# A change to a kernel

A Trainium2 kernel in raw Bass. Each change is traced through the code before it is run; then its result is given, and at the end why.

## The inputs

From the reference program:

~~~python
D_MODEL = 1024
BATCH = 1
SEQ = 512
DEPTH = 2
HG_HEADS = 4
HG_DIM = 128
HG_WIDTH = HG_HEADS * HG_DIM
HG_CHUNK = 64
NSA_HEADS = 8
NSA_KV_HEADS = 2
NSA_GROUP = NSA_HEADS // NSA_KV_HEADS
NSA_DIM = 64
NSA_WIDTH = NSA_HEADS * NSA_DIM
NSA_KV_WIDTH = NSA_KV_HEADS * NSA_DIM
CMP_LEN = 32
CMP_STRIDE = 16
CMP_HIDDEN = 256
SLC_LEN = 64
SLC_TOP = 16
SLC_QBLOCK = 32
WINDOW = 512
SWA_QBLOCK = 128
N_BRANCH = 3
MIX_WIDTH = HG_WIDTH + NSA_WIDTH
D_FF = ((8 * D_MODEL + 3 * 256 - 1) // (3 * 256)) * 256
ROPE_THETA = 10000.0
RMS_EPS = 1e-6
NEG = -1e30
FORCED_SCORE = 1e9
IN_SPLITS = (HG_WIDTH, HG_WIDTH, HG_WIDTH, HG_WIDTH, NSA_WIDTH,
             NSA_KV_WIDTH, NSA_KV_WIDTH, NSA_KV_WIDTH, NSA_KV_WIDTH, NSA_KV_WIDTH, NSA_KV_WIDTH,
             NSA_HEADS * N_BRANCH)
IN_WIDTH = sum(IN_SPLITS)
IN_SPLIT_POINTS = tuple(int(v) for v in np.cumsum(IN_SPLITS)[:-1])
DEPTH_2 = 1
HEAD_DIM = 64
FOX_HEADS = 8
FOX_WIDTH = FOX_HEADS * HEAD_DIM
DIFF_HEADS = 4
def setup_inputs(seed=0):
    out = dict(first_inputs(seed))
    for name, value in second_inputs(seed + 1).items():
        if name != "x":
            out[name + "_2"] = value
    return out
def setup_inputs(seed=0):
    import zlib
    import numpy as np
    out = dict(_drawn_inputs(seed))
    spreads = {}
    factors = {'hg_lb_logits': 5.621,
     'q_gain': 4.261,
     'k_gain': 4.115,
     'cmp_pe_k': 3.168,
     'g_mix_2': 3.455,
     'b_fgate_2': 4.58,
     'lambda_q2_2': 3.255,
     'lambda_k2_2': 8.0,
     'g_diff_sub_2': 7.875,
     'g_cross_2': 8.0,
     'g_mem_2': 8.0,
     'g_ffn_2': 2.915,
     'b_group_2': 8.0,
     'b_expert_2': 8.0,
     'g_final_2': 2.757}
    for name, (base, spread) in spreads.items():
        noise = np.random.default_rng([zlib.crc32(name.encode()), seed]).standard_normal(out[name].shape)
        drawn = base * np.exp(spread * noise) if base else spread * noise
        out[name] = __import__('jax').numpy.asarray(drawn.astype(out[name].dtype))
    for name, factor in factors.items():
        out[name] = (out[name] * factor).astype(out[name].dtype)
    return out
~~~

## The kernel

This version passes the check below. Parts that the changes do not touch are left out, as marked.

~~~python
from contextlib import ExitStack
import numpy as np
import concourse.bass as bass
from concourse import mybir
F32 = mybir.dt.float32
F32R = mybir.dt.float32r
BF16 = mybir.dt.bfloat16
I32 = mybir.dt.int32
ALU = mybir.AluOpType
ACT = mybir.ActivationFunctionType
AX = mybir.AxisListType
P = 128
T = 512
D = 1024
KO = D // P
QT = T // P
# ... lines 17 to 22 left out
MEM = 256
# ... lines 24 to 54 left out
EV = dict(
# ... lines 56 to 62 left out
    f=4, ln=4, kd=4, kqexp=4, ediff=4, eexp=4, e=4, gram=16, at=16, qk=4,
# ... lines 64 to 67 left out
    ket=3, kec=3, osum=4, oc=4, ds=3, s=3,
# ... lines 69 to 75 left out
def build(nc, ring_w, xT_in, cols_in, misc_in, tabs_in, masks_in, par_in, sel_in, pos_in, memT_in, gfin_in,
          w_gate, w_up, w_down, hm_dram, y_dram, out):
    ctx = ExitStack()
    with ctx:
        def sb(name, shape, dt=F32):
            return ctx.enter_context(nc.sbuf_tensor(name, shape, dt))
        PS = ctx.enter_context(nc.psum_tensor("PS", [P, 8, 512], F32))
# ... lines 83 to 101 left out
        mats = sb("mats", [P, 5 * P + 1])
# ... lines 103 to 108 left out
        ones_d, ones_h, ones_64, rotm, ident = (mats[:, i * P:i * P + P] for i in range(5))
        valid0 = mats[:, 5 * P:5 * P + 1]
# ... lines 111 to 150 left out
        sqe = at_(0, KO, T)
# ... lines 152 to 155 left out
        msq = at_(16384, KO, MEM)
        merged = sga[:, 0:8, :]
        weight = dict(G=(arena[:, 8192:12288], arena[:, 0:4096]), U=(arena[:, 12288:16384], arena[:, 4096:8192]),
                      D=(arena[:, 16384:20480], xraw[:, KO * T:]))
# ... lines 160 to 168 left out
        memn = sb("memn", [P, KO, MEM])
# ... lines 170 to 186 left out
        PT8 = [sq2[:, u // 2, MEM * (u % 2):MEM * (u % 2) + MEM] for u in range(4)]
        Pr6 = (rrs[:, 0, :], rrs[:, 1, :], lnb, ftmp[:, 0, :], ftmp[:, 1, :], qgn[:, 0, :])
        Pr6c = Pr6[:4] + (ftmp[:, 1, 0:MEM], ftmp[:, 1, MEM:2 * MEM])
# ... lines 190 to 200 left out
        sems = {k: ctx.enter_context(nc.semaphore(k)) for k in EV}
# ... lines 202 to 216 left out
        ckT = ekb[:, 1, :].rearrange("p (a b) -> p a b", b=MEM)
        cvt = ekb[:, 2, :].rearrange("p (a b) -> p a b", b=MEM)
# ... lines 219 to 277 left out
        def nth(name, l, n):
            return l * EV[name] + (n + CREDIT.get(name, 0))
        NSA_BANKS = (0, 1, 7)
        NSA_QT = 18
        def nsa_items():
            items = []
            for qt in range(QT):
                q = slice(qt * P, qt * P + P)
                n = P * (qt + 1)
                bank = 5 + (qt + 1) % 2
                for br in range(2):
                    for h in (0, 4, 1, 5, 2, 6, 3, 7):
# ... lines 290 to 292 left out
                        pv = [(PS[64 * g:64 * g + 64, bank, P * j:P * j + P],
# ... lines 294 to 297 left out
                    for g in range(2):
# ... lines 299 to 302 left out
                        pv = [(PS[64 * g:64 * g + 64, bank, P * j:P * j + P], VC[:, g, j, :], 0) for j in range(4)]
# ... lines 304 to 332 left out
        def cross_pairs(m0, turn, scaled):
            pairs = []
            for m in range(8):
                qt, i = m // 2, m % 2
                its = []
                for c in range(2):
                    half = slice(64 * c, 64 * c + 64)
                    its.append(dict(k=2 * (m0 + m) + c, sc=[(0, MEM, cqT[half, i, qt * P:qt * P + P], ckT[half, i, :])]))
                pairs.append(dict(m=m0 + m, qt=qt, n=MEM, nb=2, fox=True, i=i, its=its,
# ... lines 342 to 347 left out
        TURN_PAIR = [p["m"] for p in BL2 + CROSS for _ in p["turns"]]
# ... lines 349 to 369 left out
        done = slice(0, (QT - 1) * P)
        y_mix = [(fq if j < 4 else dq)[:, j % 4, done] for j in range(8)]
# ... lines 372 to 374 left out
        def _(sp):
# ... lines 376 to 379 left out
            sp.dma_start(mats[:, :], tabs_in[:, 2 * T:2 * T + 5 * P + 1]).then_inc(s_mats, 16)
# ... lines 381 to 450 left out
        def _(pool):
            def split(base, t, second=None):
                pool.wait_ge(slot[t % RING], base * (16 // RING) + 16 * (t // RING + 1))
                hi = whi[:, t % 2, :] if second is None else second
                if second is None:
# ... lines 456 to 480 left out
            with pool.Fori(0, DEPTH) as l:
                base = l * T_LAYER
                for t in range(T_FFI):
                    for j, at in enumerate(DECAYED_AT):
                        if at == t:
# ... lines 486 to 559 left out
        def _(act_e):
# ... lines 561 to 565 left out
            def norm_rstd(l, n, hn, m, mem=False, sqe=sqe):
                ln_exp_tables()
                w = MEM if mem else T
                for c in range(KO):
                    if hn is not None:
                        act_e.wait_ge(sems["h"], nth("h", l, 8 * hn + c + 1 - 8))
                    if not mem:
                        nc.scalar.activation(sqe[:, c, :], xT[:, c, :], ACT.Square).then_inc(sems["sq"], 1)
# ... lines 574 to 578 left out
                if m is not None:
# ... lines 580 to 625 left out
            def step(l, kind, i):
# ... lines 627 to 706 left out
                elif kind == "ket":
                    act_e.wait_ge(sems["ket"], nth("ket", l, i + 1))
                    nc.scalar.activation(keT[:, i, :, :], PS[:, 5 - i % 2, :].rearrange("p (a b) -> p a b", b=P),
                                         ACT.Identity).then_inc(sems["kec"], 1)
# ... lines 711 to 741 left out
            def step2(kind, i):
                l = DEPTH
                if kind == "norm":
                    norm_rstd(l, *NORMS2[i], mem=i == 1, sqe=xn if i == 3 else sqe)
# ... lines 746 to 802 left out
            def attend_nsa(l):
                ln_exp_tables()
                for s in range(len(NSA) + NSA_V + 1):
# ... lines 806 to 830 left out
                    if qt is not None:
# ... lines 832 to 851 left out
            def attend_block2(l):
                ln_exp_tables()
                for m in range(len(BL2) + B2_V):
# ... lines 855 to 865 left out
                    for c in late_chunks(m):
# ... lines 867 to 870 left out
                        nc.scalar.activation(xh[:, c, done], y_mix[c], ACT.Identity).then_inc(sems["yh"], 1)
# ... lines 872 to 890 left out
                    if len(BL2) <= m < len(BL2) + 2:
                        i = 32 + m - len(BL2)
                        act_e.wait_ge(sems["tile"], nth("tile", l, tile2_of(i) + 1))
                        nc.scalar.activation(ckT[:, i - 32, :], PS[:, (2, 7)[i % 2], 0:MEM], ACT.Identity
# ... lines 895 to 898 left out
                for st in range(2):
                    nc.scalar.activation(cvt[:, st, :], PS[:, (2, 7)[st], 0:MEM], ACT.Identity).then_inc(sems["cv"], 1)
# ... lines 901 to 956 left out
            def y_a(i, u, bank=5):
                act_e.wait_ge(MS["useD"], lin(i, u, 2, 2))
                act_e.wait_ge(MS["yd"][(u - 2) % 2], dma_of(i, u - 2))
                nc.scalar.activation(ysb[u % 2][0:TB, 0:T], PS[0:TB, bank, :], ACT.Identity).then_inc(MS["yea"], 1)
# ... lines 961 to 982 left out
        def _(v):
# ... lines 984 to 992 left out
            def stream(l, k, tile, value, buf=None):
                buf = k % 2 if buf is None else buf
# ... lines 995 to 999 left out
            def step(l, kind, i):
# ... lines 1001 to 1052 left out
                elif kind == "gram":
# ... lines 1054 to 1063 left out
                    nc.vector.tensor_copy(AT0[64:P, i, :], AT[64:P, i, :]).then_inc(sems["at"], 1)
                    v.wait_ge(sems["at"], nth("at", l, i + 1))
# ... lines 1066 to 1190 left out
            def step2(kind, i):
                l = DEPTH
                if kind == "norm" and i < 3:
                    n = NORMS2[i][0]
                    v.wait_ge(sems["rstd"], nth("rstd", l, n + 1))
                    for c in range(KO):
                        g = (M_MIX, M_MEM, M_CROSS, M_FFN)[i] + c
                        buf, src, w = (xr, xT, T) if i in (0, 2) else (memn, memn, MEM) if i == 1 else (xn, xT, T)
# ... lines 1199 to 1294 left out
                elif kind == "kouter":
# ... lines 1296 to 1298 left out
                    residual(l, lambda l, c: chunk_done(l, 7 * i, (B_WO + 8, B_CO + 2)[i], c), sums=(l, 2 + i, 1 + i), squares=xn if i else sqe)
            def add_squares(l, n, j, c, sqe=sqe):
                v.wait_ge(sems["sq"], nth("sq", l, 8 * n + c + 1))
                ins = nc.vector.tensor_tensor(sqe[:, 0, :], sqe[:, 0, :], sqe[:, c, :], ALU.add)
# ... lines 1303 to 1317 left out
            def residual(l, done_wait, late=None, sums=None, squares=sqe):
# ... lines 1319 to 1333 left out
            def add_part(l, c, bank):
# ... lines 1335 to 1338 left out
                nc.vector.tensor_tensor(xT[:, c, :], xT[:, c, :], PS[:, bank, :], ALU.add).then_inc(sems["wadd"], 1)
# ... lines 1340 to 1356 left out
            def attend_nsa(l):
                for s in range(len(NSA) + NSA_V + 2):
# ... lines 1359 to 1397 left out
                    if c is not None:
# ... lines 1399 to 1407 left out
                    if qt is not None:
# ... lines 1409 to 1437 left out
            def attend_block2(l):
                for m in range(len(BL2) + B2_V + 1):
# ... lines 1440 to 1463 left out
                    for c in late_chunks(m):
                        v.wait_ge(sems["yh"], nth("yh", l, c + 1))
                        nc.vector.tensor_tensor(xl[:, c, done], y_mix[c], xh[:, c, done], ALU.subtract
# ... lines 1467 to 1546 left out
            _, ovc, incl, ovs, addr = (rt[:, 80 + 32 * j:112 + 32 * j] for j in range(5))
# ... lines 1548 to 1730 left out
                v.wait_ge(MS["th"], lin(i, u, 1, 0))
                tt(hid_tok, sil, PS[TB:P, 3, :], ALU.mult).then_inc(MS["hm"], 1)
            def hidden_turned(i, u):
                v.wait_ge(MS["th"], lin(i, u, 1, 1))
                v.wait_ge(MS["useD"], lin(i, u, 2, -2))
                nc.vector.tensor_copy(hT[u % 2], PS[:, 4, 0:4 * TB].rearrange("p (a b) -> p a b", b=TB)
                                      ).then_inc(MS["hc"], 1)
            def xgt_v(i, u):
                v.wait_ge(MS["xt"], lin(i, u, 1, 1))
                v.wait_ge(MS["gm"], lin(i, u, 2, -2))
                tt(xgT[u % 2], turned_x[:, :, 0:TB], gain8.unsqueeze(2).broadcast_to([P, KO, TB]), ALU.mult
                   ).then_inc(MS["xea"], 1)
            def y_v(i, u, bank=6):
                v.wait_ge(MS["useD"], lin(i, u, 2, 2))
                v.wait_ge(MS["yd"][(u - 2) % 2], dma_of(i, u - 2))
                nc.vector.tensor_copy(ysb[u % 2][0:TB, T:D], PS[TB:2 * TB, bank, :]).then_inc(MS["yev"], 1)
            def moe_v(i, u, prev, next_):
                if prev:
                    hidden_turned(i, u - 1)
                hidden(i, u)
                xgt_v(i, u + 1)
                if not next_:
                    hidden_turned(i, u)
                if prev:
                    y_v(i, u - 1)
            xgt_v(0, 0)
            blocks(v, moe_v, 0, NEXP, late_tables)
            y_v(NEXP // 2 - 1, 1, 3)
            with overflow(v):
                blocks(v, moe_v, NEXP, NEXP + OVB)
                y_v((NEXP + OVB) // 2 - 1, 1, 3)
            def scaled(qt):
                v.wait_ge(MS["fs"], qt + 1)
                nc.vector.scalar_tensor_tensor(out=yg[2 * qt], in0=yg[2 * qt], scalar=small[:, 8 + qt:9 + qt],
                                               in1=gfin, op0=ALU.mult, op1=ALU.mult).then_inc(MS["ff"], 1)
            v.wait_ge(MS["te"], 16)
            v.wait_ge(MS["gf"], 16)
            for qt in range(QT):
                v.wait_ge(MS["yg"][qt], 32)
                y1, y2 = yg[2 * qt], yg[2 * qt + 1]
                nc.vector.scalar_tensor_tensor(out=y1, in0=y1, scalar=wts[:, 0, qt:qt + 1], in1=xtok[:, qt, :],
                                                     op0=ALU.mult, op1=ALU.add).then_inc(v_ch, 1)
                v.wait_ge(v_ch, v_step())
                nc.vector.scalar_tensor_tensor(out=y1, in0=y2, scalar=wts[:, 1, qt:qt + 1], in1=y1,
                                               op0=ALU.mult, op1=ALU.add).then_inc(MS["fa"], 1)
                if qt:
                    scaled(qt - 1)
            scaled(QT - 1)
        @block.tensor
        def _(pe):
            mm = nc.tensor.matmul
            def mm3(out, a, b, start, stop, skip_group_check=False):
# ... lines 1783 to 1788 stand in the diff
                if wait is None:
                    for c in range(KO):
                        ins = mm3(out, weights(t, slice(c * P, c * P + P)), (xh[:, c, :], xl[:, c, :]),
                                  start=(c == 0), stop=(c == 7))
                    return ins
                for c in range(KO):
                    pe.wait_ge(sems["xh"], nth("xh", l, wait + c + 1))
                    for w in weights(t, slice(c * P, c * P + P)):
                        mm(out, w, xh[:, c, :], start=(c == 0 and w.name == whi.name), stop=False)
                for c in range(KO):
                    pe.wait_ge(sems["xn"], nth("xn", l, (wait if wait_low is None else wait_low) + c + 1))
                    ins = mm(out, whi[:, t % 2, c * P:c * P + P], xl[:, c, :], start=False, stop=(c == 7))
                return ins
# ... lines 1802 to 1812 stand in the diff
                        ko = 2 * i + k
                        for st in range(4):
                            ins = mm3(PS[:, 2 + st, :], [x[:, ko, st * P:st * P + P] for x in (xh, xl)],
                                      weights(T_HI + i, slice(k * T, k * T + T)), start=(ko == 0), stop=(ko == 7))
                    ins.then_inc(sems["tile"], 1)
                elif kind == "v":
                    if i == 0:
                        pe.wait_ge(sems["vh"], nth("vh", l, 2))
                    pe.wait_ge(sems["split"], nth("split", l, T_V + i + 1))
                    for k in range(4):
                        ko = 4 * i + k
                        for st in range(4):
                            a = [x[:, ko, st * P:st * P + P] for x in (xh, xl)]
                            b = weights(T_V + i, slice(k * 256, k * 256 + 256))
                            for j, (x, w) in enumerate(((a[0], b[0]), (a[0], b[1]), (a[1], b[0]))):
                                ins = mm(PS[:, 2 + st // 2, 256 * (st % 2):256 * (st % 2) + 256], x, w,
                                         start=(ko == 0 and j == 0 and st % 2 == 0), stop=(ko == 7 and j == 2),
                                         skip_group_check=True)
# ... lines 1831 to 1841 stand in the diff
                        for hb, t in enumerate((first, second)):
                            a, x = (E[:, j + 1, t], E[:, j + 1, t]) if j < LEVELS - 1 else (kT[:, h, t], qT[:, h, t])
                            ins = mm(PS[64 * hb:64 * hb + 64, b, 64 * j:64 * j + 64], a, x, start=True, stop=True)
# ... lines 1845 to 1850 stand in the diff
                        pe.wait_ge(sems["kce"], nth("kce", l, 1))
                    pe.wait_ge(sems["rrstd"], nth("rrstd", l, i))
                    dst = PS[:, 6, 0:n] if i < 6 else PS[:, 5, 256:256 + n]
                    mm(dst, ones_64, sq2[:, i % 2, 0:n], start=True, stop=True).then_inc(sems["stat"], 1)
                elif kind == "rr":
                    n = T if i < 6 else CMP_N
                    pe.wait_ge(sems["qn"], nth("qn", l, i + 1))
                    pe.wait_ge(sems["rope"], nth("rope", l, i))
                    dst = PS[:, 7, 0:n] if i < 6 else PS[:, 5, 384:384 + n]
                    mm(dst, rotm, qnb[:, i % 2, 0:n], start=True, stop=True).then_inc(sems["rot"], 1)
                elif kind == "gatem":
                    pe.wait_ge(sems["evac"], nth("evac", l, 19))
                    for c in range(KO):
                        ins = mm3(PS[:, 0, :], [wsm[:, j, 24 * c:24 * c + P] for j in range(2)],
                                  (xh[:, c, :], xl[:, c, :]), start=(c == 0), stop=(c == 7))
                    ins.then_inc(sems["gatem"], 1)
                elif kind == "gatet":
                    pe.wait_ge(sems["gate"], nth("gate", l, 1))
                    for qt in range(QT):
                        ins = nc.tensor.transpose(PS[:, 0, qt * P:qt * P + P], ftmp[:, 0, qt * P:qt * P + P], ident)
                    ins.then_inc(sems["gatet"], 1)
                elif kind == "cmpt":
                    if i == 0:
                        pe.wait_ge(sems["evac"], nth("evac", l, 20))
                    elif i == 4:
                        pe.wait_ge(sems["gates"], nth("gates", l, 1))
                    kv, q = i // 4, i % 4
                    if q == 0:
                        pe.wait_ge(sems["dbuild"], nth("dbuild", l, kv + 1))
                    pe.wait_ge(sems["split"], nth("split", l, T_CMP + i + 1))
                    for pr in range(4 * q, 4 * q + 4):
                        part, j = pr // 8, pr % 8
                        rhs = DB[:, kv, part, :, :].rearrange("p g (s j) -> p g s j", j=8)[
                            :, :, part:part + CMP_N, j]
                        for hc in range(2):
                            of = 2 * CMP_N * hc
                            w = (pr % 4) * 256 + hc * P
                            ins = mm(PS[:, 1 - kv, of:of + 2 * CMP_N], ring[:, (T_CMP + i) % RING, w:w + P],
# ... lines 1889 to 1894 stand in the diff
                    w2k, w2v = misc[:, 192:320], misc[:, 320:448]
                    for g in range(2):
                        for hc in range(2):
                            ins = mm(PS[64 * g:64 * g + 64, 1, 0:CMP_N], w2k[:, 64 * hc:64 * hc + 64],
                                     hid[:, 0, hc, CMP_N * g:CMP_N * g + CMP_N], start=(hc == 0), stop=(hc == 1))
                    ins.then_inc(sems["kc"], 1)
                    for j in range(4):
                        for g in range(2):
                            for hc in range(2):
                                ins = mm(PS[32 * j:32 * j + CMP_N, 6, P + 64 * g:P + 64 * g + 64],
                                         hid[:, 1, hc, CMP_N * g:CMP_N * g + CMP_N], w2v[:, 64 * hc:64 * hc + 64],
                                         start=(hc == 0), stop=(hc == 1))
                    ins.then_inc(sems["vc"], 1)
                elif kind == "ket":
                    if i == 0:
                        pe.wait_ge(sems["qk"], nth("qk", l, 4))
                        pe.wait_ge(sems["vh"], nth("vh", l, 4))
                    if i == 2:
                        pe.wait_ge(sems["kec"], nth("kec", l, 1))
                    for h in range(4):
                        ins = nc.tensor.transpose(PS[:, 5 - i % 2, h * P:h * P + P], kT[:, h, i * P:i * P + P], ident)
# ... lines 1916 to 1924 stand in the diff
                        pe.wait_ge(sems["oc"], nth("oc", l, i - 1))
                    if i < 3:
                        pe.wait_ge(sems["kec"], nth("kec", l, i + 1))
                        for h in range(4):
                            ins = mm(PS[:, 5, h * P:h * P + P], keT[:, i, h, :], Vh[:, i, h * P:h * P + P],
                                     start=True, stop=True)
                        ins.then_inc(sems["ds"], 1)
                    for h in range(4):
                        ins = mm(PS[:, 6 + i % 2, h * P:h * P + 64], Vh[0:64, i, h * P:h * P + P], AT[0:64, 4 * h + i, :],
                                 start=(h == 0), stop=(i == 0), skip_group_check=True)
                    for h in range(4):
                        o = PS[:, 6 + i % 2, h * P:h * P + P]
                        ins = mm(o[:, 64:P], Vh[:, i, h * P:h * P + P], AT0[:, 4 * h + i, :], start=False, stop=(i == 0),
                                 skip_group_check=True)
                        if i:
                            ins = mm(o, Sst[:, h, :], qT[:, h, i * P:i * P + P], start=False, stop=True,
                                     skip_group_check=True)
                    ins.then_inc(sems["osum"], 1)
                elif kind == "hn":
                    pe.wait_ge(sems["hsq"], nth("hsq", l, i + 1))
                    if i == 0:
                        pe.wait_ge(sems["vn"], nth("vn", l, 2))
                    if i >= 2:
                        pe.wait_ge(sems["hrs"], nth("hrs", l, i - 1))
                    mm(PS[:, 2 + i % 2, :], ones_h, sq2[:, i % 2, :], start=True, stop=True).then_inc(sems["hst"], 1)
                elif kind == "attention":
                    pe.wait_ge(s_tab, 32)
                    pe.wait_ge(sems["s"], nth("s", l, 3))
                    pe.wait_ge(sems["oc"], nth("oc", l, 4))
                    attend_nsa(l)
                elif kind == "wout":
                    for k in range(4):
                        out_part(l, 7, k, 7)
                    pe.wait_ge(sems["pt"], nth("pt", l, EV["pt"]))
                    pe.wait_ge(sems["wadd"], nth("wadd", l, 6))
                    pe.wait_ge(sems["ofree"], nth("ofree", l, 4))
                    for c in range(KO):
                        for j in range(4):
                            mix_part(l, c, j)
                elif kind == "ffn":
                    for u in range(4):
                        pe.wait_ge(sems["split"], nth("split", l, T_FFI + u + 1))
                        feature_major(l, PS[:, u, :], T_FFI + u, 8 if u == 0 else None).then_inc(sems["tile"], 1)
                        if u == 2:
                            pe.wait_ge(sems["sqadd"], nth("sqadd", l, 2))
                            mm(PS[:, 4, :], ones_d, sq8[:, 0, :], start=True, stop=True).then_inc(sems["sqsum"], 1)
                    with pe.Fori(1, FFC // 2) as j:
                        for u in range(4):
                            t = T_FFI + u
                            pe.wait_ge(sems["split"], l * T_LAYER + j * 4 + (t + 1))
                            if u % 2 == 0:
                                pe.wait_ge(sems["act"], l * FFC + j * 2 + (u // 2 + 1))
                            feature_major(l, PS[:, u, :], t, None).then_inc(sems["tile"], 1)
                    kouter(l, T_FFO, T_FFO, 0, True, False, (4, 5, 6, 7))
                    pe.wait_ge(sems["act"], nth("act", l, FFC - 1))
                    kouter(l, None, T_FFO, 0, True, False, (0, 1))
                    pe.wait_ge(sems["act"], nth("act", l, FFC))
                    kouter(l, None, T_FFO, 0, True, False, (2, 3)).then_inc(sems["tile"], 1)
                    with pe.Fori(0, 4) as j:
                        for u in range(4):
                            t = T_FFO + 1 + u
                            pe.wait_ge(sems["split"], l * T_LAYER + j * 4 + (t + 1))
                            pe.wait_ge(sems["xs"], l * EV["xs"] + j * 4 + (2 + u))
                            kouter(l, None, t, 1 + u, False, False)
# ... lines 1989 to 1995 stand in the diff
                    if i == 1:
                        pe.wait_ge(sems["act_once"], ONCE["fls"])
                        pe.wait_ge(sems["sq"], nth("sq", l, 16))
                        for c in range(KO):
# ... lines 2000 to 2008 stand in the diff
                                  ).then_inc(sems["tile"], 1)
                elif kind == "flog":
                    for c in range(KO):
                        ins = mm3(PS[:, 6, :], [wsm[:, j, 8 * c:8 * c + P] for j in range(2)],
                                  (xh[:, c, :], xl[:, c, :]), start=(c == 0), stop=(c == 7))
                    ins.then_inc(sems["fl"], 1)
                elif kind == "tok":
                    t0, nt, _, sem = TOK2[i]
                    if i == 1:
                        pe.wait_ge(sems["fv"], nth("fv", 0, 4))
                    for q in range(nt):
                        pe.wait_ge(sems["split"], nth("split", l, t0 + q + 1))
                        for k in range(2):
                            ko = 2 * q + k
                            for st in range(4):
                                toks, of = slice(st * P, st * P + P), slice(k * T, k * T + T)
                                ins = mm3(PS[:, 2 + st, :], (xh[:, ko, toks], xl[:, ko, toks]), weights(t0 + q, of),
                                          start=(ko == 0), stop=(ko == 7))
                        ins.then_inc(sems["tile"], 1)
                elif kind == "rr":
                    pe.wait_ge(sems["evac"], nth("evac", l, 8 + i + 1))
                    pe.wait_ge(sems["rope"], nth("rope", l, i))
                    mm(PS[:, 7, :], rotm, qnb[:, i % 2, :], start=True, stop=True).then_inc(sems["rot"], 1)
                elif kind == "attention":
                    pe.wait_ge(sems["evac"], nth("evac", l, 16))
                    pe.wait_ge(sems["dv"], nth("dv", 0, 4))
                    attend_block2(l)
                elif kind == "cross":
                    pe.wait_ge(sems["evac"], nth("evac", l, 36))
                    attend_cross(l)
                elif kind == "merge":
                    pe.wait_ge(sems["yl"], 10)
                    for c in range(8):
                        if c == 1:
                            pe.wait_ge(sems["cv"], nth("cv", 0, 2))
                        pe.wait_ge(sems["split"], nth("split", l, B_AB + c + 1))
                        if c >= 2:
                            pe.wait_ge(sems["mrg"], nth("mrg", 0, c - 1))
                        b = 2 * (c % 2)
                        for k in range(8):
                            ins = mm3(PS[:, b + k // 4, :], weights(B_AB + c, slice(k * P, k * P + P)),
                                      (xh[:, k, :], xl[:, k, :]), start=(k % 4 == 0), stop=(k % 4 == 3))
                        ins.then_inc(sems["tile"], 1)
                elif kind == "kouter":
                    if i == 0:
                        kouter(l, B_WO, B_WO, 0, True, False, (4, 5, 6, 7))
                        pe.wait_ge(sems["mrg"], nth("mrg", 0, 7))
                        kouter(l, None, B_WO, 0, True, False, (0, 1))
                        pe.wait_ge(sems["mrg"], nth("mrg", 0, 8))
                        kouter(l, None, B_WO, 0, True, False, (2, 3)).then_inc(sems["tile"], 1)
                        for k in range(1, 6):
                            kouter(l, B_WO + k, B_WO + k, k, False, False)
                        kouter_pair(l, B_WO + 6, 6, False, whi_last)
# ... lines 2062 to 2068 stand in the diff
                    pe.wait_ge(sems["sq"], nth("sq", l, 8 * n + c + 1))
                    ins = mm(PS[:, 0, :], ones_d, sqe[:, c, :], start=False, stop=(c == 7))
                ins.then_inc(sems["sqsum"], 1)
            def kouter_pair(l, t, k, first, second, buf=None, streamed=True):
                buf = k % 2 if buf is None else buf
                halves = ((whi[:, t % 2, :], t, buf), (second, t + 1, 1 - buf))
                for j, c in PAIR:
                    hi, w, b = halves[j]
                    if c == 0:
                        pe.wait_ge(sems["split"], nth("split", l, w + 1))
                        if streamed:
                            pe.wait_ge(sems["xs"], nth("xs", l, k + j + 1))
                    of = slice(c * P, c * P + P)
                    ins = mm3(PS[:, c, :], (hi[:, of], wlo[:, w % RING, of]), (xs[:, b, 0, :], xs[:, b, 1, :]),
                              start=first and j == 0, stop=j == 1)
                    if c == 7:
                        ins.then_inc(sems["tile"], 1)
                    elif j:
                        ins.then_inc(sems["res"], 1)
            def kouter(l, wait_t, t, k, first, last, chunks=range(8), buf=None):
                if wait_t is not None:
                    pe.wait_ge(sems["split"], nth("split", l, wait_t + 1))
                    pe.wait_ge(sems["xs"], nth("xs", l, k + 1))
                buf = k % 2 if buf is None else buf
                for c in chunks:
                    ins = mm3(PS[:, c, :], weights(t, slice(c * P, c * P + P)), (xs[:, buf, 0, :], xs[:, buf, 1, :]),
                              start=first, stop=bool(last))
                    if len(chunks) < 8:
                        continue
                    if c == 7:
                        ins.then_inc(sems["tile"], 1)
                return ins
            def scores(l, pr, bank_of, nb):
                its = pr["its"]
                if pr["m"] >= nb // 2:
                    pe.wait_ge(sems["p"], nth("p", l, 2 * pr["m"] + 2 - nb))
                for it in its:
                    lo, hi, lhsT, rhs = it["sc"][0]
                    ins = mm(PS[:, bank_of(it["k"]), lo:hi], lhsT, rhs, start=True, stop=(len(it["sc"]) == 1),
                             skip_group_check=True)
                    if len(it["sc"]) == 1:
                        ins.then_inc(sems["sc"], 1)
                for it in its:
                    for j, (lo, hi, lhsT, rhs) in enumerate(it["sc"][1:]):
                        ins = mm(PS[:, bank_of(it["k"]), lo:hi], lhsT, rhs, start=False, stop=(j == len(it["sc"]) - 2),
                                 skip_group_check=True)
                        if j == len(it["sc"]) - 2:
                            ins.then_inc(sems["sc"], 1)
            def nsa_scores(l, it):
                k = it["k"]
                if k < 8 and k % 2 == 0:
                    pe.wait_ge(sems["ql"], nth("ql", l, k // 2 + 1))
                if k in (0, 10):
# ... lines 2122 to 2198 left out
            def products(l, pr, values, bank, PT):
                i, nb = pr["i"], pr["nb"]
                pe.wait_ge(sems["pt"], nth("pt", l, pr["turns"][-1] + 1))
                for kb in range(nb):
                    for j, t in enumerate(pr["turns"]):
                        if pr["fox"]:
                            o = PS[64 * j:64 * j + 64, bank, P * i:P * i + P]
                            w = values[:, kb, P * i + 64 * j:P * i + 64 * j + 64]
                        else:
                            o, w = PS[:, bank, P * i:P * i + P], values[:, kb, P * i:P * i + P]
# ... lines 2209 to 2211 left out
            def mem_keys(l, i):
# ... lines 2213 to 2217 left out
                for c in range(KO):
                    ins = mm(PS[:, (2, 7)[i % 2], 0:MEM], ring[:, t % RING, c * P:c * P + P], memn[:, c, :],
                             start=(c == 0), stop=(c == 7))
                ins.then_inc(sems["tile"], 1)
            def mem_values(l, q):
                pe.wait_ge(sems["split"], nth("split", l, B_CV + q + 1))
                pe.wait_ge(sems["evac"], nth("evac", l, 34))
                for k in range(4):
                    ko = 4 * q + k
                    for st in range(2):
                        ins = mm(PS[:, (2, 7)[st], 0:MEM], memn[:, ko, st * P:st * P + P],
                                 ring[:, (B_CV + q) % RING, k * MEM:k * MEM + MEM], start=(ko == 0), stop=(ko == 7))
# ... lines 2230 to 2274 left out
            def out_part(l, c, k, bank):
                t = T_WO + c // 2
                if k == 0:
                    pe.wait_ge(sems["split"], nth("split", l, t + 1))
                    if bank == 2 and c:
# ... lines 2280 to 2283 left out
                ins = mm3(PS[:, bank, :], weights(t, slice(of, of + P)), (woh[k], wol[k]), start=(k == 0),
# ... lines 2285 to 2299 left out
            mean_square(0, 0, 1)
# ... lines 2301 to 2323 left out
            mean_square(DEPTH, 3, 3, xn)
# ... lines 2325 to 2364 left out
            def turn_x(i, u):
                pe.wait_ge(MS["xg"][u % 2], dma_of(i, u))
                pe.wait_ge(MS["xea"], lin(i, u, 1, 0))
                for c in range(KO):
                    ins = nc.tensor.transpose(PS[:, c // 4, (c % 4) * P:(c % 4) * P + P],
                                              xg[u % 2][:, c * P:c * P + P], ident)
                ins.then_inc(MS["xt"], 1)
            def gate_up(i, u):
                pe.wait_ge(MS["xea"], lin(i, u, 1, 1))
                pe.wait_ge(MS["hm"], lin(i, u, 1, 0))
                for h in range(2):
                    pe.wait_ge(MS["wG"][2 * (u % 2) + h], (i + u // 2) * 16 + 16)
                    pe.wait_ge(MS["wU"][2 * (u % 2) + h], (i + u // 2) * 16 + 16)
                    for c in range(4 * h, 4 * h + 4):
                        of = slice(T * c, T * c + T)
                        mm(PS[0:TB, 2, :], xgT[u % 2][:, c, :], weight["G"][u % 2][:, of], start=(c == 0), stop=(c == 7))
                        ins = mm(PS[TB:P, 3, :], xgT[u % 2][:, c, :], weight["U"][u % 2][:, of], start=(c == 0),
                                 stop=(c == 7))
                    ins.then_inc(MS["gm"], 1)
            def turn_h(i, u):
                pe.wait_ge(MS["hm"], lin(i, u, 1, 1))
                pe.wait_ge(MS["hc"], lin(i, u, 1, 0))
                for c in range(4):
                    ins = mm(PS[:, 4, c * TB:c * TB + TB], hid_tok[:, c * P:c * P + P], ident[TB:P, TB:P],
                             start=True, stop=True)
                ins.then_inc(MS["th"], 1)
            def down(i, u, quarters=range(4), bank=5):
                pe.wait_ge(MS["hc"], lin(i, u, 1, 1))
                if bank == 5:
                    pe.wait_ge(MS["yea"], lin(i, u, 1, 0))
                    pe.wait_ge(MS["yev"], lin(i, u, 1, 0))
                first = isinstance(i, int) and i == u == 0
                for k in quarters:
                    if first:
                        pe.wait_ge(MS["wS"][k // 2], 16)
                    else:
                        pe.wait_ge(MS["wD"][2 * (u % 2) + k // 2], (i + u // 2) * 16 + 16 * (u % 2))
                    w = first_down[k // 2][:, 1024 * (k % 2):1024 * (k % 2) + 1024] if first else (
                        weight["D"][u % 2][:, 1024 * k:1024 * k + 1024])
                    for j in range(2):
                        ins = mm(PS[TB * j:TB * j + TB, bank + j, :], hT[u % 2][:, k, :], w[:, T * j:T * j + T],
                                 start=(k == 0), stop=(k == 3))
                    if k % 2:
                        ins.then_inc(MS["useD"], 1)
            def moe_p(i, u, prev, next_):
                if prev:
                    turn_h(i, u - 1)
                gate_up(i, u)
                turn_x(i, u + 1)
                if prev and next_:
                    down(i, u - 1)
                elif prev:
                    down(i, u - 1, range(2))
# ... lines 2418 to 2423 stand in the diff
                pe.wait_ge(MS["yea"], lin(NEXP // 2 - 1, 1, 1, 1))
                pe.wait_ge(MS["yev"], lin(NEXP // 2 - 1, 1, 1, 1))
                blocks(pe, moe_p, NEXP, NEXP + OVB)
def tile_of(t):
    return t
def steps(text):
    return [(w.rstrip("0123456789"), int(w[len(w.rstrip("0123456789")):])) for w in text.split()]
PE_STEPS = steps(
    "norm0 feat0 feat1 feat2 feat3 feat4 feat5 feat6 feat7 feat8 gram0 gram1 feat9 gram2 gram3 feat10 "
    "feat11 feat12 rs0 gram4 gram5 feat13 gram6 gram7 feat14 feat15 rs1 rs2 rr0 feat16 gram8 gram9 rr1 rs3 "
    "gram10 gram11 feat17 rr2 feat18 feat19 gatem0 gram12 rr3 gram13 rs4 gram14 gram15 rs5 hi0 rr4 hi1 hi2 "
    "hi3 rr5 v0 v1 ket0 ket1 cmpt0 ket2 cmpt1 state0 gatet0 cmpt2 state1 cmpt3 state2 cmpt4 state3 cmpt5 hn0 cmpt6 "
    "hn1 hn2 cmpt7 hn3 cmpo0 attention0 wout0 norm1 ffn0")
ACT_STEPS = steps(
    "norm0 feat0 gate_h0 feat1 feat2 feat3 decay0 feat4 feat5 feat6 gate_h1 gate_h2 gate_h3 feat7 feat8 "
    "feat9 scan0 decay1 feat10 scan1 feat11 feat12 rs0 scan2 feat13 decay2 feat14 rs1 rs2 feat15 feat16 "
    "rs3 decay3 feat17 feat18 scan3 feat19 gatem0 rs4 rs5 qs0 qs1 qs2 hi3 v1 ket0 ket1 ket2 ks0 state0 gatet0 qs3 "
    "state1 ks1 state2 state3 hn0 hn1 cmph0 hn2 hn3 cmph1 cmpo0 attention0 norm1 ffn0")
DVE_STEPS = steps(
    "norm0 gate_h0 gate_h1 scan0 decay0 scan1 gate_h2 gate_h3 gram0 gram1 decay1 gram2 gram3 qk0 gram4 "
    "vczero0 gram5 scan2 decay2 gram6 rs0 gram7 rs1 qk1 scan3 rr0 rs2 gram8 gram9 rr1 decay3 rr2 rs3 "
    "gram10 gram11 gram12 gram13 gram14 gram15 rs4 rr3 qk2 qk3 rs5 rr4 dbuild0 dbuild1 rr5 ql0 ql1 ql2 "
    "state0 state1 kl0 state2 ql3 kl1 hn0 hn1 hn2 hn3 attention0 wout0 norm1 ffn0")
def tile2_of(f):
    return f if f < 8 else f + 4 if f < 16 else f + 8 if f < 34 else B_CQ + f - 34
NORMS2 = [(0, 0, 0), (1, None, None), (2, 1, 1), (3, 2, None)]
TOK2 = [(B_FV, 4, "fv", "fv"), (B_DV, 4, "dv", "dv")]
STEPS2 = (
    [("norm", 0), ("feat", 0), ("feat", 1), ("lam", 0), ("angles", 0)] + [("feat", i) for i in range(2, 7)]
    + [("trig", 0), ("feat", 7), ("flog", 0), ("tok", 0)]
    + [("feat", 8), ("msq", 0), ("feat", 9), ("rr", 0), ("feat", 10), ("rr", 1), ("feat", 11), ("norm", 1), ("rr", 2)]
    + [x for i in range(12, 16) for x in (("feat", i), ("rr", i - 9))] + [("tok", 1), ("rr", 7)]
    + [("attention", 0), ("merge", 0), ("kouter", 0), ("norm", 2), ("feat", 34), ("feat", 35), ("cross", 0),
       ("kouter", 1), ("norm", 3)])
PAIR = [(0, 0), (0, 1)] + [x for c in range(2, 8) for x in ((0, c), (1, c - 2))] + [(1, 6), (1, 7)]
PARAMS2_AT = 204
DECAYED_AT = [7, 9, 13, 13, 17, 17, 20, 20]
A_CH = 2 + ROPES + 4
V_FIRST = 4
V_CH = 126 + V_FIRST
def lhs_tile(w):
    return w.reshape(KO, P, -1).transpose(1, 0, 2)
def ring_tiles(a):
    out = np.zeros((NTILES, P, 1024), np.float32)
    for l in range(DEPTH):
        w, base = a["w_in"][l], l * T_LAYER
        hq, hf, hi, hg, nq, kc, vc, ks, vs, kw, vw = (w[:, o:o + n] for o, n in (
            (0, 512), (512, 512), (1024, 512), (1536, 512), (2048, 512), (2560, 128), (2688, 128), (2816, 128),
            (2944, 128), (3072, 128), (3200, 128)))
        for i in range(4):
            for t, x in ((T_HF, hf), (T_HQ, hq), (T_HG, hg)):
                out[base + t + i] = lhs_tile(x[:, i * P:i * P + P]).reshape(P, -1)
# ... lines 2476 to 2495 left out
def block2_tiles(a, out):
    w = a["w_in_2"][0]
    base = DEPTH * T_LAYER
    fq, fk, fv, _, dq, dk, dv, ga, gb = (w[:, o:o + n] for o, n in (
# ... lines 2500 to 2560 left out
def constants():
# ... lines 2562 to 2574 left out
    mats = [np.full((P, P), 1.0 / D), np.full((P, P), 1.0 / P), ones_64, rot, np.eye(P), valid]
# ... lines 2576 to 2582 left out
    tabs = np.concatenate([np.cos(ang), np.sin(ang)] + mats, 1).astype(np.float32)
# ... lines 2584 to 2596 left out
def kernel(**inputs):
# ... lines 2598 to 2602 left out
    arrays = {
# ... lines 2604 to 2616 left out
        "memT_in": np.ascontiguousarray(a["mem_2"][0].T.reshape(KO, P, MEM).transpose(1, 0, 2)),
# ... lines 2618 to 2626 left out
~~~

## The check

Each version is built for the chip and then run in the instruction-level simulator with its race detector on. The run must end, and the outputs must be finite and agree with the reference within bounds. A version can fail by a data race, a semaphore race, a deadlock, NaN or inf, wrong values, a read of memory that it has not written, or a refusal by the build. The simulator fills memory that was never written with NaN and refuses most reads of bytes that still belong to an earlier tile. The race detector takes semaphore waits and drains, with what follows from them, as order. Queue order serves between TensorE's matmuls and transposes, except in the row-tile case below; on another engine it does not order a compute instruction's write after an earlier compute instruction's read, whatever the distance. It also counts as data races, when nothing orders them, two engines on one PSUM bank and 32-partition quadrant, reads included; two matmuls from different row tiles of one tiling mode into one bank and quadrant; and two Pool instructions in which different Q7 cores both read or both write the same 16 partitions, the cores being counted from each operand's start partition. A wait on an engine's compute instruction covers its earlier compute instructions. Most reads of SBUF or PSUM bytes last written under another tensor's name are refused, padding included.

## Change 1, to the kernel above

~~~diff
--- before.py
+++ after.py
@@ -1783,6 +1783,9 @@
                 mm(out, a[0], b[0], start=start, stop=False, skip_group_check=skip_group_check)
                 mm(out, a[0], b[1], start=False, stop=False, skip_group_check=skip_group_check)
                 return mm(out, a[1], b[0], start=False, stop=stop, skip_group_check=skip_group_check)
+            def keep_warm(n, bank):
+                for _ in range(n):
+                    mm(PS[:, bank, 0:MEM], ones_d, mats[:, 0:MEM], start=True, stop=True)
             def weights(t, cols):
                 return whi[:, t % 2, cols], wlo[:, t % RING, cols]
             def feature_major(l, out, t, wait, wait_low=None):
@@ -1802,11 +1805,17 @@
             def step(l, kind, i):
                 if kind == "feat":
                     t = tile_of(i)
+                    if i in (0, 8):
+                        keep_warm(6, 3)
+                    elif i == 13:
+                        keep_warm(3, 7)
                     pe.wait_ge(sems["split"], nth("split", l, t + 1))
                     pe.wait_ge(sems["evac"], nth("evac", l, i - 1))
                     feature_major(l, PS[:, i % 2, :], t, 0 if i == 0 else None).then_inc(sems["tile"], 1)
                 elif kind == "hi":
                     if i == 0:
+                        pe.wait_ge(sems["at"], nth("at", l, 13))
+                        keep_warm(4, 2)
                         pe.wait_ge(sems["at"], nth("at", l, 16))
                     pe.wait_ge(sems["split"], nth("split", l, T_HI + i + 1))
                     for k in range(2):
@@ -1831,11 +1840,12 @@
                     ins.then_inc(sems["tile"], 1)
                 elif kind == "gram":
                     h, c = i // 4, i % 4
-                    if c == 0:
-                        pe.wait_ge(sems["e"], nth("e", l, h + 1))
                     if i >= 4:
                         pe.wait_ge(sems["at"], nth("at", l, i - 3))
                     b = 2 + i % 4
+                    if c == 0:
+                        keep_warm((0, 2, 4, 0)[h], b)
+                        pe.wait_ge(sems["e"], nth("e", l, h + 1))
                     first, second = (slice(c * P + 64 * hb, c * P + 64 * hb + 64) for hb in range(2))
                     mm(PS[0:64, b, GRAM:GRAM + 64], E[:, 0, first], E[:, 0, second], start=True, stop=True)
                     for j in range(LEVELS):
@@ -1845,6 +1855,8 @@
                     ins.then_inc(sems["gram"], 1)
                 elif kind == "rs":
                     n = T if i < 6 else CMP_N
+                    if i in (0, 2):
+                        keep_warm(3, 7)
                     if i < 6:
                         pe.wait_ge(sems["evac"], nth("evac", l, 12 + i + 1))
                     else:
@@ -1889,6 +1901,7 @@
                                      rhs, start=(pr == 0 and hc == 0), stop=(pr == 15), skip_group_check=True)
                     ins.then_inc(sems["tile"], 1)
                 elif kind == "cmpo":
+                    keep_warm(6, 4)
                     pe.wait_ge(sems["hid"], nth("hid", l, 2))
                     pe.wait_ge(sems["params"], nth("params", l, 2))
                     pe.wait_ge(sems["oc"], nth("oc", l, 3))
@@ -1916,9 +1929,10 @@
                     ins.then_inc(sems["ket"], 1)
                 elif kind == "state":
                     if i == 0:
-                        pe.wait_ge(sems["kec"], nth("kec", l, 3))
                         pe.wait_ge(sems["rope"], nth("rope", l, 6))
                         pe.wait_ge(sems["rrstd"], nth("rrstd", l, 6))
+                        keep_warm(2, 7)
+                        pe.wait_ge(sems["kec"], nth("kec", l, 3))
                     if i >= 1:
                         pe.wait_ge(sems["s"], nth("s", l, i))
                     if i >= 2:
@@ -1989,7 +2003,7 @@
                     for k in range(17, FFC - 2):
                         kouter(l, T_FFO + k, T_FFO + k, k, False, False)
                     kouter_pair(l, T_FFO + FFC - 2, FFC - 2, False, whi_last)
-                    mean_square(l + 1, 0, 1)
+                    mean_square(l + 1, 0, 1, done=nth("h", l, 9))
             def step2(kind, i):
                 l = DEPTH
                 if kind == "norm":
@@ -2000,9 +2014,11 @@
                             ins = mm(PS[:, 6, 0:MEM], ones_d, msq[:, c, :], start=(c == 0), stop=(c == 7))
                         ins.then_inc(sems["sqsum"], 1)
                     elif i == 2:
-                        mean_square(l, i, i)
+                        mean_square(l, i, i, done=nth("h", l, 1))
                 elif kind == "feat":
                     t = tile2_of(i)
+                    if i in (0, 34):
+                        keep_warm(6, 3)
                     pe.wait_ge(sems["split"], nth("split", l, t + 1))
                     pe.wait_ge(sems["evac"], nth("evac", l, i - 1))
                     feature_major(l, PS[:, i % 2, :], t, {0: 0, 34: 8}.get(i), {0: 0, 34: 16}.get(i)
@@ -2062,7 +2078,10 @@
                     else:
                         pe.wait_ge(sems["ofree"], nth("ofree", l, 8))
                         kouter_pair(l, B_CO, 8, True, whi_last, streamed=False)
-            def mean_square(l, n, j, sqe=sqe):
+            def mean_square(l, n, j, sqe=sqe, done=None):
+                if done is not None:
+                    pe.wait_ge(sems["h"], done)
+                    keep_warm(6, 0)
                 pe.wait_ge(sems["sqadd"], nth("sqadd", l, j))
                 mm(PS[:, 0, :], ones_d, sqe[:, 0, :], start=True, stop=False)
                 for c in (6, 7):
@@ -2418,6 +2437,7 @@
                     turn_h(i, u)
                     down(i, u - 1, range(2, 4))
                     down(i, u, bank=2)
+            keep_warm(10, 3)
             turn_x(0, 0)
             blocks(pe, moe_p, 0, NEXP, late_rows)
             with overflow(pe):
~~~

### Trace

1. The hunks in order.
 - New `keep_warm(n, bank)`: n fp32 matmuls of `ones_d` on `mats[:, 0:MEM]` into `PS[:, bank, 0:256]`, no increment.
 - `feat`: bank 3 at i=0 and 8, bank 7 at i=13.
 - `hi0`: new wait `at` 13, bank 2, then the old wait `at` 16.
 - `gram`: the `e` wait moves below the `at` wait, with 0/2/4/0 matmuls into bank b between.
 - `rs` 0 and 2: bank 7.
 - `cmpo`: bank 4.
 - `state0`: `kec` 3 moves after `rope` 6 and `rrstd` 6, with bank 7 between.
 - `mean_square`: optional `done` wait on `h`, bank 0; passed at the end of `ffn` and in block 2's norm 2.
 - Block 2 `feat` 0 and 34: bank 3.
 - Before `turn_x(0, 0)`: 10 matmuls into bank 3.

2. Operands. `mats` is `[P, 641]` fp32, filled by one DMA with `s_mats`; columns 0:256 are `ones_d` and `ones_h`, so they are initialised together. The first use follows `mean_square(0, 0, 1)`, which already reads `ones_d`. K is 128, M is 128, N is 256, and the output is 1 KiB inside one 2 KiB bank. This is legal. The array use is full height, so no second row tile of one mode arises.

3. What can a filler damage? It clears and sets `has_written` bits and overwrites 256 columns, so it must not fall inside an open group, nor on a bank another engine is still reading. The Trainium skill's PSUM page says matmuls land in issue order and that a `first_mm` clears the whole bank's bits. In this kernel the first real matmul that follows in the filler's bank must therefore have `start=True`; each place is tested for readers, and some for that too.

4. `feat0`, bank 3. The last user is the previous layer's `kouter`, with chunk 3 read by the DVE residual. PE has just run `mean_square`, which for c in (6, 7) waits `sq` 8n+c+1; ACT's square of chunk 7 waits `h` for chunk 7 (`nth("h", l, 8 * hn + c + 1 - 8)`). A wait on DVE's chunk 7 covers chunk 3's read. For layer 0 no printed line uses bank 3 earlier. `feat8` comes before `gram0` in `PE_STEPS`, so only feature groups on banks 0 and 1 lie between. Clean.

5. `feat13`, `rs0`, `rs2`, bank 7. In `PE_STEPS`, `rs0` precedes `feat13`, and `rs2` stands directly before `rr0`, the first step to write bank 7 in the layer (`dst = PS[:, 7, 0:n]`). `rs` itself writes bank 6. Bank 7's previous reader is the residual of chunk 7, covered by the same `sq` wait. All three fillers come before the first live value.

6. `gram`. With c=0, i is 0, 4, 8 or 12 and b = 2. For i=4 the wait is `at` 1, for i=8 it is `at` 5, for i=12 it would be `at` 9, though h=3 has count 0. Gram i−4 used the same bank, and its `at` increment sits on the final copy into `AT0`, after DVE's PSUM read. The filler comes after that wait. Could the moved `e` wait deadlock? PE releases nothing between the two waits, and both were needed before; no cycle is added. Each gram output then uses `start=True, stop=True`, so bits cannot leak.

7. `hi0`, bank 2. `at` 13 means gram 12 is evacuated; 2 + 12 % 4 = 2. Grams 13 to 15 use banks 3 to 5, untouched by the filler. The write to banks 3 to 5 still follows `at` 16. `hi` opens with `start=(ko == 0)`. Closed.

8. `state0`, bank 7. Last written by `rr5`; `rope` counts its readers (`rr` i waits `rope` i), so `rope` 6 says rr5's output was consumed. The filler comes after it. `kec` 3 still precedes the first use of `keT`. `state1` is the next printed writer of bank 7, opening with `start=(h == 0)`, which clears the bank's bits for the later `start=False` columns. The swap of waits adds no PE increment that ACT needs: `ket2` was issued before.

9. `cmpo`, bank 4, before any wait of its own. Who read bank 4? `ket1` wrote `5 - i % 2` = 4, and ACT's copy gives `kec` 2; PE passed `kec` 3 at `state0`. `hi`'s bank 4 was released by `vh` 4 before `ket0`. `v` uses banks 2 and 3, `hn` 2 and 3, `cmpt` 1 and 0, `state` 5, 6, 7. No open group lives in bank 4.

10. `mean_square` with `done`. At the end of `ffn`, `nth("h", l, 9)`: the next layer's norm asks for chunk c at `nth("h", l + 1, c - 7)`. With sixteen per layer (wout 8, ffn 8) that is `h` 9 + c of layer l, so `h` 9 is chunk 0. The body of `residual` is left out, but ACT's square of `xT[:, 0, :]` relies on the same count as completion of chunk 0, whose addition reads bank 0. After it, DVE reads banks 1 to 7. Could the wait hang? `sqadd` below already depends on chunk 0's square, hence on the same `h`. The following real matmul has `start=True`. In block 2, norm 2 has hn = 1, giving `h` c + 1; `done` is `h` 1, again chunk 0.

11. Block 2 `feat` 0 and 34, bank 3. Both directly follow a `mean_square` that waited for squares of chunks 6 and 7, so the residual's read of bank 3 is finished. `feat` 34 and 35 use banks 0 and 1. `merge`'s banks 0 to 3 were rewritten by `kouter` 0 after the `mrg` waits. No reader remains.

12. The MoE filler, bank 3. `turn_x(0, 0)` waits for the gathered rows `xg`, but the filler runs before that wait. Is bank 3 still being read? The last printed user is `kouter` 1, covered by `mean_square(DEPTH, 3, 3, xn)`. The PE lines from 2301 to 2364, where routing stands, are left out, so any bank-3 use there is not shown. `gate_up(0, 0)` later writes `PS[TB:P, 3, :]` with `start=(c == 0)`, so the filler cannot alter results; only an unseen reader could collide.

13. Weighing. No values can change: every filler is followed on its bank by a group that begins afresh. No wait is lost, and the moved ones have no PE increment between them. The riskiest new access is the ten matmuls into bank 3 before `turn_x(0, 0)`; for printed users it is closed by the `sq` waits in `mean_square(DEPTH, 3, 3, xn)`, while routing's banks are unseen. Should it fail, a bank conflict there would be the likely form. The forecast is a pass.

Verdict before the run: it passes the check (chance of passing: 76 in 100).

### Result

The version passed the check. It also gave the right result on a Trainium2 chip.

## Why change 1 passed

A near version failed with a data race:

~~~text
PsumBankConflict: PSUM bank conflict (core 0): PE WRITE(PS) and the earlier DVE READ(PS) both use PSUM bank 2, partitions 0-31, and nothing orders them: the earlier instruction is DVE instruction #152 and engine PE is only synchronized with DVE instructions through #149.
Prior Instruction I-4137 : DVE TensorCopy out=[dt.float32@arena_set+15360:[[20480, 64], [1, 64]]] in=[dt.float32@PS_set+1472:[[4096, 64], [1, 64]]] 
Current Instruction I-7798 :  PE Matmult out=[dt.float32@PS_set+1024:[[4096, 128], [1, 256]]] in=[dt.float32@mats_set:[[641, 128], [1, 256]], dt.float32@mats_set:[[641, 128], [1, 128]]] start_tensor_calc=True stop_tensor_calc=True tile_size=(128, 128) tile_position=(0, 0) 
~~~

From that version to this one:

~~~diff
--- before.py
+++ after.py
@@ -1810,6 +1810,4 @@
                     elif i == 13:
                         keep_warm(3, 7)
-                    elif i == 17:
-                        keep_warm(3, 2)
                     pe.wait_ge(sems["split"], nth("split", l, t + 1))
                     pe.wait_ge(sems["evac"], nth("evac", l, i - 1))
@@ -1817,4 +1815,5 @@
                 elif kind == "hi":
                     if i == 0:
+                        pe.wait_ge(sems["at"], nth("at", l, 13))
                         keep_warm(4, 2)
                         pe.wait_ge(sems["at"], nth("at", l, 16))
~~~

The place that could most easily have broken is the filler `keep_warm(4, 2)` before `hi0`. Gram 12 uses `b = 2 + i % 4`, bank 2, and gram 15's own wait reaches only `at` 12, which is gram 11. The line `pe.wait_ge(sems["at"], nth("at", l, 13))` orders the filler after gram 12's evacuation; grams 13 to 15 sit in banks 3 to 5.

The near version lacked that wait and also had `keep_warm(3, 2)` at feat 17. There PE had just issued gram 11, whose wait is `at` 8, while gram 8 in bank 2 needs `at` 9. In the message PE writes 256 columns, computed from `mats`, into bank 2 while a DVE copy reads from 1472, which is 1024 + 448, with DVE known only through #149 and the read at #152. It does not name the step; likely it is feat 17, which comes earlier in `PE_STEPS`.

Columns 0 to 255 and 448 to 511 do not overlap. The rule is by bank and quadrant, from the message, and the Trainium skill's PSUM page says that disjoint columns of one bank still collide. The `gram` filler is safe because it follows the `at` i − 3 wait on the same bank.

The trace in hindsight. The forecast was right. Step 7 decided it: `at` 13 covers gram 12 in bank 2. Step 6 closed the like risk for the `gram` fillers. Step 13 ranked the bank 3 filler before `turn_x(0, 0)` as riskiest, and the near run shows bank 2 to be the tight spot. Steps 6 and 10 rested in part on left-out DVE lines and on `h` counting sixteen per layer; step 12 left the routing lines open; step 13's "every filler is followed on its bank by a group that begins afresh" needs left-out attention lines for bank 4. The pass settles that the simulator met no conflict at these places.

To carry over. When dummy matmuls are added to fill idle time, find the last reader of the chosen PSUM bank on another engine and check that a wait already passed covers it, even if the columns are disjoint.
